# A change to a kernel

A Trainium2 kernel in Tile. Each change is traced through the code before it is run; then its result is given, and at the end why.

## The inputs

From the reference program:

~~~python
D_MODEL = 1024
BATCH = 1
SEQ = 128
DEPTH = 2
DEC_BATCH = 1
DEC_SEQ = 512
PAST_LEN = 128
GRID_W = 64
N_DIRS = 2
D_A = D_MODEL // 4
RW_HEAD = 64
H_A = D_A // RW_HEAD
LORA_W = 64
LORA_A = 64
LORA_G = 128
D_B = D_MODEL // 2
DIFF_DH = 64
H_B = D_B // (2 * DIFF_DH)
D_C = D_MODEL // 4
HY_ORDER = 2
HY_DIRS = 2
HY_BANDS = 16
HY_EMB = 1 + 2 * HY_BANDS
HY_FFN = 64
HY_TARGET = 1e-2
HY_SHORT_PCT = 0.3
HY_LONG_PCT = 1.5
D_FF = 4 * D_MODEL
ROPE_BASE = 10000.0
Q_BLOCK = 128
RMS_EPS = 1e-6
GN_EPS = 64e-5
COL_SIZES = (3 * D_A, 2 * LORA_W, 2 * LORA_A, LORA_G, D_B, D_B, D_B, 3 * D_C)
IN_COLS = sum(COL_SIZES)
kernel_name = 'hybrid_rwkv7_diffattn_hyena_dit_step'
_first_inputs = setup_inputs
_narrow_inputs = setup_inputs
~~~

The reference program's inputs, by name, type and shape:

~~~text
x_prompt: float32 [1, 128, 1024]
x_sample: float32 [1, 512, 1024]
state_rwkv: float32 [1, 2, 2, 4, 64, 64]
cache_k: float32 [1, 2, 128, 4, 2, 64]
cache_v: float32 [1, 2, 128, 4, 128]
c: float32 [1, 1024]
c_ctx: float32 [1024]
w_mod: float32 [2, 1024, 6144]
b_mod: float32 [2, 6144]
g_mix_pre: float32 [2, 1024]
g_mix_post: float32 [2, 1024]
g_ffn_pre: float32 [2, 1024]
g_ffn_post: float32 [2, 1024]
w_in: float32 [2, 1024, 3456]
rwkv_conv: float32 [2, 3, 768]
rwkv_w0: float32 [2, 2, 256]
rwkv_w2: float32 [2, 2, 64, 256]
rwkv_a0: float32 [2, 2, 256]
rwkv_a2: float32 [2, 2, 64, 256]
rwkv_g2: float32 [2, 128, 256]
rwkv_kk: float32 [2, 256]
rwkv_ka: float32 [2, 256]
rwkv_rk: float32 [2, 4, 64]
rwkv_ln_w: float32 [2, 256]
rwkv_ln_b: float32 [2, 256]
diff_lq1: float32 [2, 64]
diff_lk1: float32 [2, 64]
diff_lq2: float32 [2, 64]
diff_lk2: float32 [2, 64]
diff_subln: float32 [2, 128]
hy_conv_w: float32 [2, 3, 768]
hy_conv_b: float32 [2, 768]
hy_w1: float32 [2, 33, 64]
hy_b1: float32 [2, 64]
hy_freq: float32 [2, 64]
hy_w2: float32 [2, 64, 64]
hy_b2: float32 [2, 64]
hy_w3: float32 [2, 64, 1024]
hy_decay: float32 [2, 256]
hy_bias: float32 [2, 2, 256]
w_out: float32 [2, 1024, 1024]
w_ff1: float32 [2, 1024, 4096]
w_ff2: float32 [2, 4096, 1024]
~~~

## The kernel

This version passes the check below. Parts that the changes do not touch are left out, as marked.

~~~python
import math
from contextlib import ExitStack
import numpy as np
import concourse.bass as bass
import concourse.tile as tile
from concourse import mybir
F32 = mybir.dt.float32
F32R = mybir.dt.float32r
F16 = mybir.dt.float16
AF = mybir.ActivationFunctionType
ALU = mybir.AluOpType
AX = mybir.AxisListType
PSUM = bass.MemoryType.PSUM
P = 128
NL = 2
TL = 512
TC = 128
T = TL + TC
NT = T // P
D = 1024
KD = D // P
CW = math.exp(-0.5)
MAGIC = 1.5 * 2.0 ** 23
TWO_PI_HI = 6.28125
TWO_PI_LO = 2.0 * math.pi - 6.28125
V_GMP, V_GFP, V_RCONV, V_W0, V_A0, V_KK, V_KA, V_RK, V_LNW, V_LNB = 0, 8, 16, 34, 38, 42, 44, 46, 48, 50
V_HCONV, V_HCB, V_HBIAS, V_SUBLN, V_B1, V_FREQ, V_B2 = 52, 70, 76, 80, 81, 82, 83
NV = 84
def _round12(x):
    m, e = np.frexp(np.asarray(x, np.float64))
    return np.ldexp(np.rint(m * 4096.0) / 4096.0, e)
def _hl(c):
    h = _round12(c)
    return h.astype(np.float32), _round12(c - h).astype(np.float32)
def _consts():
# ... lines 36 to 41 left out
    tt, ss = s, t
# ... lines 43 to 64 left out
    cs = np.stack([np.tile(np.cos(ang), (2, 1)), np.tile(np.sin(ang) * sgn, (2, 1))], 1)
# ... lines 66 to 69 left out
        tl = np.linspace(0.0, 1.0, L, dtype=f32)[:, None]
# ... lines 71 to 87 left out
    def pack(ms):
        out = []
        for m in ms:
            h, l = _hl(m)
            for q in (h, l):
                out.append(q.reshape(-1, P, q.shape[1]).transpose(1, 0, 2).reshape(P, -1))
        return np.ascontiguousarray(np.stack(out, 1).reshape(P, -1))
# ... lines 95 to 99 left out
class Net:
    def __init__(self, ctx, tc, I, O, dbg=None, nl=NL):
        self.ctx, self.tc, self.nc, self.I, self.O = ctx, tc, tc.nc, I, O
        self.dbg = dbg or {}
        self.nl = nl
        self.n = 0
        self.rr = self.nff = 0
    def psum(self, c, **kw):
        for nm, n in kw.items():
            self.n += 1
            setattr(self, nm, c.enter_context(self.tc.tile_pool(name=f"{nm}_{self.n}", bufs=n, space=PSUM,
                                                                reuse_waits="tile")))
    def sb(self, c, name, bufs, side=None):
        self.n += 1
        kw = {} if side is None else {"side": side}
        return c.enter_context(self.tc.tile_pool(name=f"{name}_{self.n}", bufs=bufs, reuse_waits="tile", **kw))
    def t(self, pool, shape, dt=F32, tag=None, nm=None, bufs=None):
        self.n += 1
        nm = nm or tag
        kw = {} if bufs is None else {"bufs": bufs}
        return pool.tile(shape, dt, name=f"{nm}_{self.n}", tag=tag, **kw)
    def split(self, h, l, src, he="v", le="v"):
        self.copy(he, h, src)
        eng = {"v": self.nc.vector, "g": self.nc.gpsimd}[le]
        eng.tensor_tensor(out=l, in0=src, in1=h.bitcast(F32), op=ALU.subtract)
    def copy(self, e, out, in_):
        if e == "a":
            self.nc.scalar.copy(out, in_)
        elif e == "v":
            self.nc.vector.tensor_copy(out, in_)
        else:
            self.nc.gpsimd.tensor_copy(out, in_)
    def pairA(self, dt, nm):
        x = self.t(self.pA, [P, 2, T], dt, "A", nm)
        return x[:, 0], x[:, 1]
    def pb2(self, nm="b2"):
        return self.t(self.b2, [P, 2, 512], F32, "b2", nm)
    def phz(self, nm="hz"):
        return self.t(self.hz, [P, 2, 512], F32, "hz", nm)
    def pb1(self, nm="b1"):
        return self.t(self.b1, [P, 512], F32, "b1", nm)
    def pc1(self, nm="c1"):
        return self.t(self.c1, [P, 512], F32, "c1", nm)
    def tr(self, out, in_):
        self.nc.tensor.transpose(out, in_, self.ident)
    def mm3(self, out, a, b, first, last):
        nc = self.nc
        nc.tensor.matmul(out, a[0], b[0], start=first, stop=False)
        nc.tensor.matmul(out, a[0], b[1], start=False, stop=False)
        nc.tensor.matmul(out, a[1], b[0], start=False, stop=last)
    def hl_tiles(self, pool):
        if pool is None:
            return self.t(self.pwh, [P, 1024], F32R, "wh"), self.t(self.pwl, [P, 1024], F32R, "wl")
        return tuple(self.t(pool, [P, 1024], F32R, tg) for tg in ("sh", "sl"))
    def load_w(self, src, pool=None):
        nc = self.nc
        r = self.t(self.pwr, [P, 1024], F32, "wr")
        nc.sync.dma_start(r, src)
        h, l = self.hl_tiles(pool)
        self.rr += 1
        self.split(h, l, r, he="a" if self.rr % 2 else "v", le="g" if self.rr % 3 == 0 else "v")
        return h, l
    def col(self, i, n=1, p0=0, p1=P):
        return self.vec[p0:p1, i:i + n]
    def setup(self):
        nc, tc, ctx, I = self.nc, self.tc, self.ctx, self.I
        ep = lambda *a, **k: ctx.enter_context(tc.tile_pool(*a, **k))
        self.pc = ep(name="const", bufs=1)
        self.pl = ep(name="layer", bufs=2)
        self.pwr, self.pwh, self.pwl = ep(name="wr", bufs=3), ep(name="wh", bufs=2), ep(name="wl", bufs=2)
        self.pA = ep(name="A", bufs=8)
# ... lines 171 to 173 left out
        def cload(name, shape, dt=F32):
            x = self.t(pc, shape, dt, name)
            (nc.sync if dt == F32 else nc.gpsimd).dma_start(x, I["k_" + name])
            return x
# ... lines 178 to 201 left out
        nc, I = self.nc, self.I
        pl = self.pl
# ... lines 204 to 229 left out
        nc, I = self.nc, self.I
        ps = self.t(self.pm, [P, 512], F32, self.pmtag, "psmod")
# ... lines 232 to 258 left out
    def mt(self, pool, nm):
        return self.t(pool, [P, T], F32, "S", nm)[:, :512]
    def mod_cols(self, rows, js):
        ps = self.t(self.pm, [P, 512], F32, self.pmtag, "pscol")
        for a, j in enumerate(js):
            for q in range(4):
                o = (a * 4 + q) * 2
                self.nc.tensor.matmul(ps[:, o:o + 2], rows[:, q * P:(q + 1) * P], self.i2[:, j], start=True, stop=True)
        return ps[:, :16].rearrange("p (k c) -> p k c", c=2)
    def mod_scale(self, ps, gi, nm, vec):
        g = self.t(self.pl, [P, KD, 2], F32, nm)
        self.nc.vector.scalar_tensor_tensor(out=g, in0=ps, scalar=1.0,
                                            in1=vec[:, gi:gi + 8].unsqueeze(2).to_broadcast([P, KD, 2]),
                                            op0=ALU.add, op1=ALU.mult)
        return g
    def mod_shift(self, ps, nm):
        s = self.t(self.pl, [P, KD, 2], F32, nm)
        self.nc.vector.tensor_copy(s, ps)
        return s
    def mod_rows(self, rows, js):
        d = self.t(self.pd, [2, 1024], F32, f"grow{self.n}")
        for a, j in enumerate(js):
            self.nc.sync.dma_start(d[:, a * 512:a * 512 + 512], rows[32 * j:32 * j + 2])
        return d
    def mod_gate(self, d, pool):
        out = []
        for c in range(2):
            g = self.t(pool, [P, 1024], F32, f"gate{c}", bufs=1)
            self.nc.sync.dma_start(g, d[c:c + 1].partition_broadcast(P))
            out.append(g.rearrange("p (a b) -> p a b", a=2))
        return out
    def mods(self, l, pool):
        rs = []
        yield from self.mod_group(l, 0, pool, rs)
        self.S1 = self.mod_shift(self.mod_cols(rs[0], (0, 1)), "S1")
        self.G1 = self.mod_scale(self.mod_cols(rs[0], (2, 3)), V_GMP, "G1", self.vecs[l])
        yield
    def mods_late(self, l, pool, out):
        rs = []
        yield from self.mod_group(l, 1, pool, rs)
        d1 = self.mod_rows(rs[0], (0, 1))
        S2 = self.mod_shift(self.mod_cols(rs[0], (2, 3)), "S2")
        yield
        yield from self.mod_group(l, 2, pool, rs)
        G2 = self.mod_scale(self.mod_cols(rs[1], (0, 1)), V_GFP, "G2", self.vecs[l])
        d2 = self.mod_rows(rs[1], (2, 3))
        out += [d1, S2, G2, d2]
        yield
        if l + 1 < self.nl:
            yield from self.mods(l + 1, pool)
    def rstd(self, pool, ss, n, eps, shape, nm="rstd"):
        r = self.t(pool, shape, F32, nm + "m")
        self.nc.gpsimd.tensor_scalar(out=r, in0=ss, scalar1=1.0 / n, scalar2=eps, op0=ALU.mult, op1=ALU.add)
        o = self.t(pool, shape, F32, nm)
        self.nc.gpsimd.tensor_tensor(out=o, in0=r, in1=self.mhalf[:shape[0]].to_broadcast(shape), op=ALU.pow)
        return o
    def denseA(self, src, act, apart=False):
        h, l = self.load_w(src)
        ps = self.pb2("psA")
        def mm(k, i, a, b, hf):
            self.nc.tensor.matmul(ps[:, hf, :320], (h, l)[a][:, k * P:(k + 1) * P],
                                  act[b][k][:, hf * 320:hf * 320 + 320],
                                  start=k == 0 and i == 0, stop=k == KD - 1 and i == 2)
        parts = ((0, 0, 0), (1, 0, 1), (2, 1, 0))
        if apart:
            for hf in range(2):
                for k in range(KD):
                    for p in parts:
                        mm(k, *p, hf)
        else:
            for k in range(KD):
                for p in parts:
                    for hf in range(2):
                        mm(k, *p, hf)
        return ps[:, :, :320]
    def denseB(self, pss, srcs, act, order=None, need=None):
        n = len(srcs)
        order = order or range(n)
        for q, i in enumerate(order):
            for k in (2 * i, 2 * i + 1) if need else ():
                need(k)
            w = self.load_w(srcs[i])
            for j in range(NT):
                self.pairs(pss[j], w, act, i, j, q == 0, q == n - 1)
    def pairs(self, ps, w, act, i, j, first, last):
        for kk in range(2):
            k = 2 * i + kk
            a = (act[0][k][:, j * P:(j + 1) * P], act[1][k][:, j * P:(j + 1) * P])
            b = (w[0][:, kk * 512:kk * 512 + 512], w[1][:, kk * 512:kk * 512 + 512])
            self.mm3(ps, a, b, first and kk == 0, last and kk == 1)
    def five(self):
        return [self.pc1("psB") for _ in range(NT)]
    def dense_apart(self, ws, act):
        n = len(ws)
        for j in range(NT):
            ps = self.pc1("psD")
            for i in range(n):
                self.pairs(ps, ws[i], act, i, j, i == 0, i == n - 1)
            yield j, ps
    def ff_load(self, sa, px):
        w = {"raw": self.t(self.pwr, [P, 1024], F32, "wr", "ffa")}
        self.nc.sync.dma_start(w["raw"], sa)
        self.ff_split(w, w["raw"], ("B11", "B21"), px)
        return w
    def ff_split(self, w, x, nm, px):
        h, l = self.hl_tiles(None if self.nff % 2 else px)
        self.nff += 1
        self.split(h, l, x, "a", "v")
        for i, n in enumerate(nm):
            w[n] = (h[:, i * 512:i * 512 + 512], l[:, i * 512:i * 512 + 512])
    def ff_load_rest(self, w, sb, px):
        nc = self.nc
        a = w["raw"]
        b, t = (self.t(self.pwr, [P, 1024], F32, "wr", nm) for nm in ("ffb", "fft"))
        nc.sync.dma_start(b, sb)
        t4 = self.t(px, [P, 512], F32, "x4r", bufs=1)
        lo, hi = slice(0, 512), slice(512, 1024)
        sub = lambda o, x, y: nc.gpsimd.tensor_tensor(out=o, in0=x, in1=y, op=ALU.subtract)
        sub(t[:, hi], b[:, hi], b[:, lo])
        sub(b[:, lo], b[:, lo], a[:, lo])
        sub(t[:, lo], b[:, hi], b[:, lo])
        sub(t4, t[:, lo], a[:, hi])
        self.ff_split(w, b, ("T1", "B22"), px)
        self.ff_split(w, t, ("T2", "T3"), px)
        x = self.t(px, [P, 2, 512], F32R, "x4", bufs=1)
        self.split(x[:, 0], x[:, 1], t4, "a", "v")
        w["T4"] = (x[:, 0], x[:, 1])
    def ff_prod(self, w, a):
        ps = self.pc1("psF")[:, :320]
        for i in range(4):
            self.mm3(ps, [x[:, i * P:i * P + P] for x in w], a[i], i == 0, i == 3)
        return ps
    def ff_pair(self, w, A, tmp, out, early=False):
        nc = self.nc
        r = self.t(tmp, [P, 2, 2, 320], F32, "ym", "ffr")
        c11, c21, c12, c22 = r[:, 0, 0], r[:, 0, 1], r[:, 1, 0], r[:, 1, 1]
        add = lambda o, a, b, e=nc.vector, op=ALU.add: e.tensor_tensor(out=o, in0=a, in1=b, op=op)
        nc.scalar.copy(c12, self.ff_prod(w["B11"], A["A11"]))
        yield
        add(c11, c12, self.ff_prod(w["B21"], A["A12"]))
        yield
        if early:
            nc.scalar.activation(c21, self.ff_prod(w["T4"], A["A22"]), AF.Copy, scale=-1.0)
        nc.scalar.copy(c22, self.ff_prod(w["T1"], A["S1"]))
        add(c12, c12, self.ff_prod(w["T2"], A["S2"]))
        if early:
            add(c21, c21, c12, nc.gpsimd)
        p7 = self.ff_prod(w["T3"], A["S3"])
        add(c21, c21 if early else c12, p7)
        add(c12, c12, c22, nc.gpsimd)
        add(c22, c12, p7)
        add(c12, c12, self.ff_prod(w["B22"], A["S4"]))
        if not early:
            add(c21, c21, self.ff_prod(w["T4"], A["A22"]), op=ALU.subtract)
        for i, (h, l) in enumerate(out):
            x = r[:, i].rearrange("p a t -> p (a t)")
            nc.vector.scalar_tensor_tensor(out=x, in0=x, scalar=0.0, in1=x, op0=ALU.max, op1=ALU.mult)
            self.split(h, l, x, "a", "v")
        yield
    def ff_first(self, ys):
        A = {"A11": [], "A12": []}
        for y in ys:
            x = self.t(self.pA, [P, 2, 2, 320], F32R, "A", "ffA")
            self.split(x[:, 0], x[:, 1], y[:, :, :320], "a", "v")
            for b in range(2):
                A[("A11", "A12")[b]].append((x[:, 0, b], x[:, 1, b]))
        return A
    def ff_rest(self, ys, A, pool, tmp, parts):
        nc = self.nc
        v, g = nc.vector, nc.gpsimd
        tt = lambda e, o, a, b, op=ALU.subtract: e.tensor_tensor(out=o, in0=a, in1=b, op=op)
        for n in ("A22", "S1", "S2", "S3", "S4"):
            A[n] = []
        ts = {}
        for c0, c1, ks in parts:
            c = slice(c0, c1)
            for i in ks:
                y = ys[i]
                if i not in ts:
                    tl = lambda pl, tg: self.t(pl, [P, 2, 2, 320], F32R, tg, "ffS")
                    t1, t2 = (tl(*((pool, "Ax") if i < 2 else (self.pA, "A"))) for _ in range(2))
                    if i % 2 == 0:
                        t3 = tl(pool, "Ax")
                    ts[i] = (t1, t2, t3)
                    for n, x, q in (("A22", t2, 0), ("S1", t1, 0), ("S2", t1, 1), ("S3", t2, 1), ("S4", t3, i % 2)):
                        A[n].append((x[:, 0, q], x[:, 1, q]))
                t1, t2, t3 = ts[i]
                s = self.t(tmp, [P, 4, 320], F32, "f", "ffs")
                a11, a12 = y[:, 0, c0:c1], y[:, 1, c0:c1]
                a21, a22 = y[:, 0, 320 + c0:320 + c1], y[:, 1, 320 + c0:320 + c1]
                self.split(t2[:, 0, 0, c], t2[:, 1, 0, c], a22, "a", "v")
                tt(v, s[:, 0, c], a21, a22, ALU.add)
                tt(v, s[:, 1, c], s[:, 0, c], a11)
                tt(g, s[:, 2, c], a11, a21)
                tt(g, s[:, 3, c], a12, s[:, 1, c])
                self.split(t1[:, 0, :, c], t1[:, 1, :, c], s[:, :2, c], "a", "v")
                self.split(t2[:, 0, 1, c], t2[:, 1, 1, c], s[:, 2, c], "a", "v")
                self.split(t3[:, 0, i % 2, c], t3[:, 1, i % 2, c], s[:, 3, c], "a", "v")
            yield
    def conv(self, u, w0, step, out, bias=None):
        nc = self.nc
        wm, wc, wp = (self.col(w0 + j * step) for j in range(3))
        if bias is None:
            nc.scalar.activation(out, u, AF.Copy, scale=wc)
        else:
            nc.scalar.activation(out, u, AF.Identity, scale=wc, bias=bias)
        for a, b in ((0, TL), (TL, T)):
            nc.vector.scalar_tensor_tensor(out=out[:, a + 1:b], in0=u[:, a:b - 1], scalar=wm, in1=out[:, a + 1:b],
                                           op0=ALU.mult, op1=ALU.add)
            nc.vector.scalar_tensor_tensor(out=out[:, a:b - 1], in0=u[:, a + 1:b], scalar=wp, in1=out[:, a:b - 1],
                                           op0=ALU.mult, op1=ALU.add)
    def h2(self, x):
        return x.rearrange("p (h n) -> p h n", h=2)
    def mm640(self, lhsT, rhs, parts=P):
        ps = self.phz("ps640")
        pairs = lhsT if isinstance(lhsT, list) else [(lhsT, rhs)]
        for hf in range(2):
            for i, (a, b) in enumerate(pairs):
                self.nc.tensor.matmul(ps[:parts, hf, :320], a, b[:, hf * 320:hf * 320 + 320],
                                      start=i == 0, stop=i == len(pairs) - 1)
        return ps[:parts, :, :320]
    def headscale(self, pool, sq, n, eps, fn):
        nc = self.nc
        ps = self.pb1("pshs")
        for j in range(NT):
            nc.tensor.matmul(ps[:, 2 * j:2 * j + 2], sq[:, j * P:(j + 1) * P], self.hsum, start=True, stop=True)
        m = self.t(pool, [P, 2 * NT], F32, "hsm")
        nc.vector.tensor_scalar(out=m, in0=ps[:, :2 * NT], scalar1=1.0 / n, scalar2=eps, op0=ALU.mult, op1=ALU.add)
# ... lines 487 to 491 left out
        for a, b in ((0, 384), (384, T)):
            ps = self.pb1("pshb")
            for j in range(a, b, P):
                self.tr(ps[:, j - a:j - a + P], rb[:, j:j + P])
            fn(slice(a, b), ps[:, :b - a])
            yield
    def attention(self, l, pool, head, fill):
# ... lines 499 to 502 left out
        for n in range(len(todo) + 2):
            if n < len(todo):
                h, j = todo[n]
                if j == 0:
                    head = nxt
                    self.at_v(l, h, head)
                    head["yb"] = self.t(pool, [P, T], F32, "yb", bufs=1)
                if j == 2 and h < 3:
                    nxt = self.at_head(l, h + 1)
                units.append({"j": j, "h": h, "head": head})
            for k, f in enumerate(stages):
                if 0 <= n - k < len(todo):
                    f(units[n - k], pool)
            if n >= 16:
                next(fill, None)
        for _ in fill:
            pass
    def at_tile(self, nm):
        return self.t(self.pA, [P, 2, T], F32, "A", nm)
    def at_head(self, l, h):
        nc, I = self.nc, self.I
# ... lines 524 to 530 left out
        for m in range(2):
            r = slice(64 * m, 64 * m + 64)
            nc.sync.dma_start(qp[r, m, TL:], self.Qd[h][r, TL:])
        for isq in range(2):
# ... lines 535 to 539 left out
            if isq:
                for m in range(2):
                    r = slice(64 * m, 64 * m + 64)
                    nc.vector.tensor_tensor(out=qp[r, m, :TL], in0=u[r], in1=sh[r], op=ALU.add)
            else:
                nc.vector.tensor_tensor(out=kr[:, :TL], in0=u, in1=sh, op=ALU.add)
        return {"kr": kr, "qp": qp}
    def at_v(self, l, h, head):
        vt = self.at_tile("vt").rearrange("p a t -> p (a t)")[:, :(NT + 1) * P].rearrange("p (j t) -> p j t", t=P)
        hs = slice(h * P, (h + 1) * P)
        self.nc.sync.dma_start(vt[:, :NT], self.Vd[:, :, hs])
        self.nc.sync.dma_start(vt[:, NT], self.I["cache_v"][l][:, hs])
        head["vt"] = vt
    def at_scores(self, u, pool):
        nc, H, j = self.nc, u["head"], u["j"]
        lat = j < 4
        nk = u["nk"] = T if lat else TC
        pm = []
        s = self.t(pool, [P, 2], F32, "asum")
        for m in range(2):
            q = H["qp"][:, m, j * P:(j + 1) * P]
            ps = self.t(self.pss, [P, 1024], F32, "pss")
            if lat:
                nc.tensor.matmul(ps[:, :TL], q, H["kr"][:, :TL], start=True, stop=True)
                nc.tensor.matmul(ps[:, TL:T], q, H["kr"][:, TL:T], start=True, stop=True)
            else:
                nc.tensor.matmul(ps[:, :TC], q, H["kr"][:, T:T + TC], start=True, stop=True)
            mn = self.t(pool, [P, 1], F32, "amin")
            nc.vector.tensor_reduce(out=mn, in_=ps[:, :nk], axis=AX.X, op=ALU.min)
# ... lines 569 to 597 left out
        on = self.t(pool, [P, P], F32, "aon")
        ss = self.t(pool, [P, 1], F32, "ass")
        nc.scalar.activation(on, o, AF.Square, accum_out=ss)
# ... lines 601 to 610 left out
    def emit_mix(self, pool, mix, k):
        if k < 2:
            x = self.rw[k]["mix"]
            mix[0][k], mix[1][k] = x[:, 0], x[:, 1]
            return
        y = self.t(self.pwr, [P, 1024], F32, "wr", "ym")[:, :T]
        self.nc.sync.dma_start(y, self.Yd[k])
        x = self.t(pool, [P, 2, T], F32R, "M", bufs=6)
        self.split(x[:, 0], x[:, 1], y, "a", "g" if k % 3 == 2 else "v")
        mix[0][k], mix[1][k] = x[:, 0], x[:, 1]
        if "mix" in self.dbg:
            self.nc.sync.dma_start(self.dbg["mix"][k], y)
    @staticmethod
    def weave(*gens, back=None):
        gens = list(gens)
        while gens:
            for g in list(gens):
                try:
                    next(g)
                except StopIteration:
                    gens.remove(g)
            if back is not None:
                next(back, None)
    @staticmethod
    def mesh(*gens):
        gens = list(gens)
        while gens:
            for g in list(gens):
                try:
                    next(g)
                    yield
                except StopIteration:
                    gens.remove(g)
    @staticmethod
    def chain(*gens):
        for g in gens:
            yield from g
    def rw_operands(self, l, ur, pool, tmp):
        nc, I = self.nc, self.I
# ... lines 650 to 663 left out
        nc.scalar.activation(ug, ug0, AF.Tanh, scale=0.5)
        nc.vector.tensor_scalar(out=ug, in0=ug, scalar1=0.5, scalar2=0.5, op0=ALU.mult, op1=ALU.add)
        S = lambda nm: self.t(ptmp, [P, T], F32, "S", nm)
        self.rw = [{"ug": ug, "g2": g2} for _ in range(2)]
        def pair(nm):
            self.npair += 1
            if self.npair > 10:
                return self.t(self.pA, [P, 2, T], F32, "A", nm)
            return self.t(self.pA2, [P, 2, T], F32, "A2", nm)
        def start(p):
            w = self.rw[p]
            r, k, v = (ur[2 * i + p] for i in range(3))
            s = S("ksq")
            nc.scalar.activation(s, k, AF.Square, scale=self.col(V_KK + p))
            kk = S("kk")
            vt = self.t(pk, [P, T], F32, "vt")
            w.update(r=r, k=k, v=v, kk=kk, kds=self.t(pk, [P, T], F32, "bon"),
                     vt=vt.rearrange("p (j t) -> p j t", j=NT), s=[None] * 2, done=set())
            yield from self.headscale(psm, s, 0.25, 4e-12, lambda sl, bc: nc.vector.scalar_tensor_tensor(
                out=kk[:, sl], in0=k[:, sl], scalar=self.col(V_KK + p), in1=bc, op0=ALU.mult, op1=ALU.mult))
            yield from self.tokmajor(vt, v)
        def prep(p):
            return [self.rw_prep(l, p, d, self.rw[p], uw, ua, w2, a2, smask, S, pair, prw, psm) for d in range(2)]
        def tail(p):
            w = self.rw[p]
            toks = [pair("tok") for _ in range(2)]
            for d, tok in enumerate(toks):
                w["s"][d]["tok"] = tok.rearrange("p q (j t) -> p q j t", j=NT)
                for q in range(2):
                    yield from self.tokmajor(tok[:, q], w["s"][d]["BK"][:, q].rearrange("p j t -> p (j t)"))
            kds = w["bon"] = w["kds"]
            nc.vector.scalar_tensor_tensor(out=kds, in0=w["r"], scalar=self.col(V_RK + p), in1=kds,
                                           op0=ALU.mult, op1=ALU.mult)
            yield from self.each640([(self.bones, kds)], lambda sl, ps: nc.vector.tensor_tensor(
                out=kds[:, sl], in0=w["v"][:, sl], in1=ps, op=ALU.mult))
# ... lines 699 to 708 left out
        def groups(p):
            ss = self.rw[p]["s"]
            g = [{"ent": [(ss[d], j) for j in ss[d]["order"][a:a + 2]]} for a in (0, 2) for d in range(2)]
            return g + [{"ent": [(ss[0], 4), (ss[1], 4)]}]
# ... lines 713 to 720 left out
        def one_dir(p, Gs, d):
            for G, idx in ((Gs[d], (0, 1)), (Gs[2 + d], (0, 1)), (Gs[4], (d,))):
                while "tf" not in G:
                    yield
                yield from self.rw_states(l, p, G, idx, w_[p]["vt"], w_[p]["y5"], w_[p]["done"], pool)
            ready[p] += 1
        def finish_when(p):
            while ready[p] < 2:
                yield
            yield from finish(p)
        def inv_at(g, tick):
            for _ in range(tick):
                yield
            yield from g
# ... lines 735 to 760 left out
        for _ in back:
            pass
    def each640(self, pairs, fn):
        for hf in range(2):
            sl = slice(hf * 320, hf * 320 + 320)
            ps = self.pb1("ps640")[:, :320]
            for i, (a, b) in enumerate(pairs):
                self.nc.tensor.matmul(ps, a, b[:, sl], start=i == 0, stop=i == len(pairs) - 1)
            fn(sl, ps)
            yield
    def rw_prep(self, l, p, d, w, tw, ua, w2, a2, smask, S, pair, pool, psm):
        nc, I = self.nc, self.I
# ... lines 773 to 784 left out
        L = S("L")
# ... lines 786 to 799 left out
        ZR = pair("ZR")
        Z, R = ZR[:, 0], ZR[:, 1]
        nc.scalar.activation(R, Lc, AF.Exp, scale=-CW)
        pend = self.t(pool, [P, NT], F32, "pend", bufs=4)
        nc.vector.tensor_copy(pend, v5(R)[:, :, end])
        nc.scalar.activation(Z, sw, AF.Exp, scale=-CW)
        pi = L
        nc.scalar.activation(pi, Lc, AF.Exp, scale=CW)
# ... lines 808 to 810 left out
        BK = pair("BK")
# ... lines 812 to 834 left out
    def tokmajor(self, out, src):
        for a, b in ((0, 384), (384, T)):
            ps = self.pb1("pstr")
            for j in range(a, b, P):
                self.tr(ps[:, j - a:j - a + P], src[:, j:j + P])
            self.nc.scalar.copy(out[:, a:b], ps[:, :b - a])
            yield
    def bank4(self, pool, tag):
        return self.t(pool, [P, 512], F32, tag).rearrange("p (u t) -> p u t", u=4)
    def rw_inverse(self, G, pG, pool, ci):
# ... lines 845 to 871 left out
        H = lambda nm, bufs, dt=F16: self.t(pG, [P, 4, P], dt, nm, bufs=bufs)
# ... lines 873 to 881 left out
        ps = self.bank4(self.px, "px")
# ... lines 883 to 906 left out
        ps = self.bank4(self.px, "px")
# ... lines 908 to 911 left out
        ps = self.bank4(self.px, "px")
# ... lines 913 to 917 left out
    def rw_states(self, l, p, G, idx, vt, yacc, done, pool):
        nc, O = self.nc, self.O
        gb, gk, tf = G["gb"], G["gk"], G["tf"]
        for i in idx:
# ... lines 922 to 932 left out
            X = self.t(pool, [P, P], F32, "sX")
# ... lines 934 to 938 left out
            SA = self.t(pool, [P, P], F32, "sA")
# ... lines 940 to 976 left out
    def sinp(self, pool, out, x, shape):
        nc = self.nc
        q = self.t(pool, shape, F32, "hs", "hq")
        nc.vector.tensor_scalar(out=q, in0=x, scalar1=1.0 / (2.0 * math.pi), scalar2=MAGIC, op0=ALU.mult, op1=ALU.add)
        nc.vector.tensor_scalar(out=q, in0=q, scalar1=-MAGIC, scalar2=None, op0=ALU.add)
        nc.vector.scalar_tensor_tensor(out=x, in0=q, scalar=-TWO_PI_HI, in1=x, op0=ALU.mult, op1=ALU.add)
        nc.vector.scalar_tensor_tensor(out=x, in0=q, scalar=-TWO_PI_LO, in1=x, op0=ALU.mult, op1=ALU.add)
        nc.vector.tensor_scalar(out=x, in0=x, scalar1=3.14159250, scalar2=-3.14159250, op0=ALU.min, op1=ALU.max)
        nc.scalar.activation(out, x, AF.Sin)
    def filter_nets(self, tp):
        nc, I = self.nc, self.I
# ... lines 988 to 1024 left out
    def filter_spectra(self, l, f, tp):
# ... lines 1026 to 1028 left out
        for o in range(2):
# ... lines 1030 to 1056 left out
            for cs, op in enumerate((ALU.add, ALU.subtract)):
# ... lines 1058 to 1065 left out
                F = self.t(tp, [P, 2, 512], F32, "hF", bufs=1)
# ... lines 1067 to 1089 left out
    def cload(self, pool, shape, src, tag, bufs):
        x = self.t(pool, shape, F32R, tag, bufs=bufs)
        self.nc.gpsimd.dma_start(x, src)
        return x
    def hyena_consts(self, pool):
        f = [self.cload(pool, [P, 1024], self.I["k_dftf"][:, i * 1024:(i + 1) * 1024], f"dftf{i}", 1) for i in range(4)]
        f = [x.rearrange("p (q k c) -> p q k c", q=2, k=2) for x in f]
        self.dftf = {(par, cs): f[2 * par + cs] for par in range(2) for cs in range(2)}
        c = self.cload(pool, [P, 1024], self.I["k_dftc"], "dftc", 1)
        self.dftc = c.rearrange("p (s q c) -> p s q c", s=4, q=2)
    def dft_piece(self, pool, src, par, cs):
        i = par * 2 + cs
        x = self.cload(pool, [P, 1024], self.I[src][:, i * 1024:(i + 1) * 1024], "dft", 4)
        return x.rearrange("p (q k c) -> p q k c", q=2, k=2)
    def long_conv(self, l, o, z, gate, pool, last=False):
        nc = self.nc
        nrm = self.nrm[l]
        H = lambda dt, nm: self.t(pool, [P, 512], dt, "H", nm, bufs=13)
        c2 = lambda x: x.rearrange("p (a c) -> p a c", c=256)
        F = []
# ... lines 1110 to 1129 left out
        Z = []
# ... lines 1131 to 1147 left out
        ps = self.pb1("psz")
# ... lines 1149 to 1152 left out
        def cmul(zr, zi, fr, fi, w):
            t1, t2, t3 = (c2(H(F32, "cm"))[:, :w] for _ in range(3))
            nc.vector.tensor_tensor(out=t1, in0=zr, in1=fr, op=ALU.mult)
            nc.gpsimd.tensor_tensor(out=t2, in0=zi, in1=fi, op=ALU.mult)
            nc.vector.tensor_tensor(out=t1, in0=t1, in1=t2, op=ALU.subtract)
            nc.vector.tensor_tensor(out=t3, in0=zr, in1=fi, op=ALU.mult)
            nc.gpsimd.tensor_tensor(out=zi, in0=zi, in1=fr, op=ALU.mult)
            nc.vector.tensor_tensor(out=t3, in0=t3, in1=zi, op=ALU.add)
            return t1, t3
        fm = [F[cs][:, :1024].rearrange("p (m f c) -> p m f c", m=2, f=2) for cs in range(2)]
        ym = [cmul(c2(Z[0][m]), c2(Z[1][m]), fm[0][:, m], fm[1][:, m], 2) for m in range(2)]
# ... lines 1164 to 1205 left out
    def hyena(self, l, x, pool):
        c = self.cload(pool, [P, 1024], self.I["k_dftc"], "dftc", 1)
        self.dftc = c.rearrange("p (s q c) -> p s q c", s=4, q=2)
        z1 = self.long_conv(l, 0, x[4:6], x[0:2], pool)
        z2 = self.long_conv(l, 1, z1, x[2:4], pool, True)
        for ct in range(2):
            self.nc.sync.dma_start(self.Yd[6 + ct], z2[ct])
# ... lines 1213 to 1226 left out
    def norm_tok(self, x, out, pool, junk=None):
        nc = self.nc
        ss = self.t(pool, [P, 1], F32, "ss")
        nc.scalar.activation(out if junk is None else junk, x, AF.Square, accum_out=ss)
        r = self.rstd(pool, ss, D, 1e-6, [P, 1])
        nc.vector.tensor_scalar(out=out, in0=x, scalar1=r, scalar2=None, op0=ALU.mult)
    def act_tiles(self):
        x = [self.t(self.pA, [P, 2, T], F32R, "A", f"act{k}") for k in range(KD)]
        return [y[:, 0] for y in x], [y[:, 1] for y in x]
    def norm_raw(self, xn, j0, j1, G, S, ys):
        nc = self.nc
        a, b = j0 * P, j1 * P
        for i in range(4):
            for q in range(2):
                k = i + 4 * q
                y = ys[i][:, q]
                ps = self.pb1("pstr")
                for j in range(j0, j1):
                    self.tr(ps[:, j * P - a:j * P - a + P], xn[j][:, k * P:(k + 1) * P])
                c = int(j0 == 4)
                if c and q:
                    nc.vector.tensor_scalar(out=y[:, a:b], in0=ps[:, :b - a], scalar1=G[:, k, c:c + 1],
                                            scalar2=S[:, k, c:c + 1], op0=ALU.mult, op1=ALU.add)
                else:
                    nc.scalar.activation(y[:, a:b], ps[:, :b - a], AF.Identity, scale=G[:, k, c:c + 1],
                                         bias=S[:, k, c:c + 1])
    def norm_feat(self, xn, j0, j1, G, S, act, pool, two=False):
        nc = self.nc
        a, b = j0 * P, j1 * P
# ... lines 1256 to 1267 left out
    def prologue(self, xsrc, setup):
# ... lines 1269 to 1271 left out
            ph = self.sb(c, "hf", 2, "right")
# ... lines 1273 to 1294 left out
        return act
    def column(self, l, i, act, out, apart=False, scale=1.0):
        ps = self.denseA(self.I["w_in"][l, i], act, apart)
        self.nc.scalar.activation(self.h2(out), ps, AF.Copy, scale=scale)
        if "u" in self.dbg:
            self.nc.sync.dma_start(self.dbg["u"][i], out)
    def hyena_rwkv_columns(self, l, act, pR, ph, stack):
        hx = []
        for i in range(6):
# ... lines 1304 to 1306 left out
            self.conv(u, V_HCONV + i, 6, x, bias=self.col(V_HCB + i))
            hx.append(x)
        self.hyena(l, hx, self.sb(stack, "hy", 1))
        ur = [None] * 9
        for i in (6, 7, 8, 0, 2, 4, 1, 3, 5):
# ... lines 1312 to 1320 left out
    def qkv_columns(self, l, act, pv):
        nc, I, O = self.nc, self.I, self.O
        for h in range(4):
            for i in (4 + h, h):
                u = self.t(self.pS, [P, T], F32, "S")
                self.column(l, i, act, u, scale=-0.125 if i < 4 else 1.0)
                nc.sync.dma_start(self.Qd[i], u)
                if i >= 4:
# ... lines 1329 to 1342 left out
    def layer(self, l, act, xsrc, xdst):
        nc, tc, I, O = self.nc, self.tc, self.I, self.O
        self.vec = self.vecs[l]
        last = l == self.nl - 1
        self.nlam, self.slw, self.omka, self.hb, self.hka = self.sm[l]
        dram = lambda nm, shape: self.t(self.pd, shape, F32, f"{nm}{l}")
        self.Yd = [dram(f"mix{i}_", [P, T]) for i in range(KD)]
        self.Qd = [dram(f"qk{i}_", [P, T]) for i in range(8)]
# ... lines 1351 to 1353 left out
        cR, c = ExitStack(), ExitStack()
        self.pS = self.sb(c, "q", 4, "right")
        pR = self.sb(cR, "ur", 9, "right")
        with ExitStack() as c1:
            self.psum(c1, b2=2, hz=1)
            with ExitStack() as ch:
                ur = self.hyena_rwkv_columns(l, act, pR, self.sb(ch, "hx", 1), ch)
            self.pA2 = self.sb(c, "ra", 10)
            prw = self.sb(c, "rw", 2)
            pk = self.sb(c, "rk", 2)
            ptmp, psm = self.sb(cR, "rt", 7, "right"), self.sb(cR, "rv", 2, "right")
            for _ in self.rw_operands(l, ur, (pk, prw), (ptmp, psm)):
                pass
            head0 = self.qkv_columns(l, act, ptmp)
        cR.close()
        prs, prg = self.sb(c, "rs", 2, "right"), self.sb(c, "rg", 2, "right")
        with ExitStack() as ca:
            self.psum(ca, pss=2, pst=1, pso=1)
            self.attention(l, self.sb(ca, "at", 2), head0, self.rw_begin(prs, prg))
        with c:
            self.psum(c, px=3, pq=2, pm=1)
            self.pmtag = "pm"
            self.rw_scan(l, prs, prg, self.sb(c, "rf", 1), self.mods_late(l, self.pS, late))
        d1, S2, G2, d2 = late
        with ExitStack() as c0:
            self.psum(c0, c1=6)
            pacc = self.sb(c0, "acc", 1, "right")
            acc = [self.t(pacc, [P, D], F32, f"acc{j}") for j in range(NT)]
            pm = self.sb(c0, "nm", 2, "right")
            pwx = self.sb(c0, "wx", 2, "right")
            with ExitStack() as c:
                pM = self.sb(c, "M", 1)
                pw = self.sb(c, "w4", 2)
                px = self.sb(c, "x", 3)
                gate = self.mod_gate(d1, px)
                mix = [[None] * KD, [None] * KD]
                pss = self.five()
                self.denseB(pss, [I["w_out"][l, 0, i] for i in range(4)], mix, (1, 2, 3, 0),
                            lambda k: self.emit_mix(pM, mix, k))
                for j in range(NT):
                    self.copy("a", acc[j][:, :512], pss[j])
                ws = [self.load_w(I["w_out"][l, 1, i], pw if i < 2 else None) for i in range(4)]
                for j, ps in self.dense_apart(ws, mix):
                    x = self.t(px, [P, D], F32, "x")
                    nc.sync.dma_start(x, xsrc[j])
                    self.postnorm([acc[j][:, :512], ps], x, gate[j == 4], pm)
                    nc.sync.dma_start(x1d[j], x)
                    if "x1" in self.dbg:
                        nc.sync.dma_start(self.dbg["x1"][j], x)
                    self.norm_tok(x, acc[j], pm)
                    if j == 2:
                        ys = [self.t(self.pA, [P, 2, T], F32, "A", "yr") if i < 2 else
                              self.t(pm, [P, 2, T], F32, "ym", "yr") for i in range(4)]
                        self.norm_raw(acc, 0, 3, G2, S2, ys)
                        A = self.ff_first(ys)
            cx = ExitStack()
            pax = self.sb(cx, "Ax", 6, "right")
            pf = self.sb(c0, "f", 8)
            wsrc = lambda p: (I["w_ff1"][l, 2 * p], I["w_ff1"][l, 2 * p + 1])
            fresh = lambda: [self.t(pf, [P, 2, T], F32R, "f") for _ in range(2)]
            parts = lambda fs: [(x[:, 0], x[:, 1]) for x in fs]
            for ch in range(4):
                f = []
                if ch == 0:
                    f = [fresh(), fresh()]
                    w = [self.ff_load(wsrc(0)[0], pwx)]
                    self.ff_load_rest(w[0], wsrc(0)[1], pwx)
                    w.append(self.ff_load(wsrc(1)[0], pwx))
                    g = [self.ff_pair(w[p], A, pm, parts(f[p]), True) for p in range(2)]
                    for _ in range(2):
                        for x in g:
                            next(x)
                    rest = self.ff_rest(ys, A, pax, pf, ((0, 192, (0, 1, 2)), (192, 320, (0, 1, 2)), (0, 320, (3,))))
                    self.norm_raw(acc, 3, 4, G2, S2, ys)
                    next(rest)
                    self.norm_raw(acc, 4, 5, G2, S2, ys)
                    for _ in rest:
                        pass
                    self.ff_load_rest(w[1], wsrc(1)[1], pwx)
                    for x in g:
                        for _ in x:
                            pass
                for p in range(len(f), 4):
                    f.append(fresh())
                    q = 4 * ch + p
                    w = self.ff_load(wsrc(q)[0], pwx)
                    self.ff_load_rest(w, wsrc(q)[1], pwx)
                    for _ in self.ff_pair(w, A, pm, parts(f[p])):
                        pass
                fs = [x for y in f for x in y]
                fh, fl = [x[:, 0] for x in fs], [x[:, 1] for x in fs]
                if ch == 3:
                    cx.close()
                    px = self.sb(c0, "x", 2, "right")
                    gate = self.mod_gate(d2, px)
                for hf in range(2):
                    src = [I["w_ff2"][l, ch, hf, i] for i in range(4)]
                    hs = slice(hf * 512, hf * 512 + 512)
                    if ch < 3 or hf == 0:
                        pss = self.five()
                        self.denseB(pss, src, (fh, fl))
                        for j in range(NT):
                            if ch == 0:
                                self.copy("a", acc[j][:, hs], pss[j])
                            else:
                                nc.vector.tensor_tensor(out=acc[j][:, hs], in0=pss[j], in1=acc[j][:, hs], op=ALU.add)
            if not last:
                act = self.act_tiles()
            ws = [self.load_w(x, pwx if i < 2 else px) for i, x in enumerate(src)]
            for j, ps in self.dense_apart(ws, (fh, fl)):
                x = self.t(px, [P, D], F32, "x")
                nc.sync.dma_start(x, x1d[j])
                a = acc[j][:, 512:]
                nc.vector.tensor_tensor(out=a, in0=ps, in1=a, op=ALU.add)
                self.postnorm([acc[j][:, :512], a], x, gate[j == 4], pm)
                nc.sync.dma_start(xdst[j], x)
                if not last:
                    self.norm_tok(x, acc[j], pm)
                    if j == 2:
                        self.norm_feat(acc, 0, 3, self.G1, self.S1, act, pm)
            if not last:
                self.norm_feat(acc, 3, 5, self.G1, self.S1, act, pm)
        return act
    def run(self):
        setup = self.setup()
        next(setup)
        x0 = self.I["x"]
        xs = [x0] + [self.t(self.pd, [NT, P, D], F32, f"x2_{l}") for l in range(self.nl - 1)] + [self.O["y"]]
        self.Fd = [self.t(self.pd, [2, 2, P, 1280], F32, f"spec{l}") for l in range(self.nl)]
        act = self.prologue(x0, setup)
        for l in range(self.nl):
            act = self.layer(l, act, xs[l], xs[l + 1])
_COLS_A = list(range(1152, 2176)) + list(range(0, 1152)) + list(range(2688, 3456))
def _arrays(inp):
    A = np.ascontiguousarray
# ... lines 1489 to 1504 left out
    def cols(x):
        return x.reshape(NL, -1, P).transpose(0, 2, 1)
    def pad(x):
        return np.concatenate([x, np.zeros_like(x)], 1)[:, :, None]
# ... lines 1509 to 1528 left out
_OUTS = {"y": (NT, P, D), "stT": (NL, 2, 2, P, 64), "ck": (NL, 4, P, P), "cv": (NL, P, 512)}
def _results(o):
    y = o["y"].reshape(T, D)
    st = o["stT"].reshape(NL, 2, 4, 64, 64).transpose(0, 1, 2, 4, 3)[None]
    ck = o["ck"].reshape(NL, 4, 2, 64, P).transpose(0, 4, 1, 2, 3)[None]
    cv = o["cv"].reshape(NL, P, 4, P)[None]
    A = np.ascontiguousarray
    return A(y[None, TL:]), A(y[None, :TL]), A(st), A(ck), A(cv)
def kernel(**inputs):
    import concourse.bacc as bacc
    from concourse.bass_utils import run_bass_kernel_spmd
    arrays = _arrays(inputs)
    nc = bacc.Bacc("TRN2", target_bir_lowering=False, num_devices=1)
    I = {k: nc.dram_tensor(f"in_{k}_dram", v.shape, mybir.dt.from_np(v.dtype), kind="ExternalInput").ap()
         for k, v in arrays.items()}
    O = {k: nc.dram_tensor(f"out_{k}_dram", s, F32, kind="ExternalOutput").ap() for k, s in _OUTS.items()}
    with tile.TileContext(nc, schedule_with_timeline_sim=True) as tc, ExitStack() as ctx:
        Net(ctx, tc, I, O).run()
    r = run_bass_kernel_spmd(nc, [{f"in_{k}_dram": v for k, v in arrays.items()}], core_ids=[0])
    return _results({k: r.results[0][f"out_{k}_dram"] for k in _OUTS})
~~~

## The check

Each version is built for the chip and then run in the instruction-level simulator with its race detector on. The run must end, and the outputs must be finite and agree with the reference within bounds. A version can fail by a data race, a semaphore race, a deadlock, NaN or inf, wrong values, a read of memory that it has not written, or a refusal by the build. The simulator fills memory that was never written with NaN and refuses most reads of bytes that still belong to an earlier tile. Tile gives a tile its slot at its first write; tiles of one tag take their slots in the order in which the code first writes them, while other ready work may be reordered; a deadlock over slots is found when the kernel is built. The race detector takes semaphore waits and drains, with what follows from them, as order. Queue order serves between TensorE's matmuls and transposes, except in the row-tile case below; on another engine it does not order a compute instruction's write after an earlier compute instruction's read, whatever the distance. It also counts as data races, when nothing orders them, two engines on one PSUM bank and 32-partition quadrant, reads included; two matmuls from different row tiles of one tiling mode into one bank and quadrant; and two Pool instructions in which different Q7 cores both read or both write the same 16 partitions, the cores being counted from each operand's start partition. A wait on an engine's compute instruction covers its earlier compute instructions. Most reads of SBUF or PSUM bytes last written under another tensor's name are refused, padding included.

## Change 1, to the kernel above

~~~diff
--- before.py
+++ after.py
@@ -388,33 +388,44 @@
         for i in range(4):
             self.mm3(ps, [x[:, i * P:i * P + P] for x in w], a[i], i == 0, i == 3)
         return ps
-    def ff_pair(self, w, A, tmp, out, early=False):
+    def ff_plain(self, sa, sb, px, A, tmp, f):
+        nc = self.nc
+        w = [self.load_w(x, px) for x in (sa, sb)]
+        w = [[(h[:, q:q + 512], l[:, q:q + 512]) for q in (0, 512)] for h, l in w]
+        yield
+        r = self.t(tmp, [P, 2, 2, 320], F32, "f", "ffr")
+        for hf in range(2):
+            for c in range(2):
+                ps = self.pc1("psF")[:, :320]
+                for q in range(2):
+                    for i in range(4):
+                        self.mm3(ps, [x[:, i * P:i * P + P] for x in w[c][q]], A[("A11", "A12", "A21", "A22")[2 * hf + q]][i],
+                                 q == 0 and i == 0, q == 1 and i == 3)
+                nc.scalar.activation(r[:, c, hf], ps, AF.Relu)
+            yield
+        f += [self.t(tmp, [P, 2, T], F32R, "f") for _ in range(2)]
+        self.ff_square(r, [(x[:, 0], x[:, 1]) for x in f])
+        yield
+    def ff_square(self, r, out):
+        for i, (h, l) in enumerate(out):
+            x = r[:, i].rearrange("p a t -> p (a t)")
+            self.nc.vector.scalar_tensor_tensor(out=x, in0=x, scalar=0.0, in1=x, op0=ALU.max, op1=ALU.mult)
+            self.split(h, l, x, "a", "v")
+    def ff_pair(self, w, A, tmp, out):
         nc = self.nc
         r = self.t(tmp, [P, 2, 2, 320], F32, "ym", "ffr")
         c11, c21, c12, c22 = r[:, 0, 0], r[:, 0, 1], r[:, 1, 0], r[:, 1, 1]
         add = lambda o, a, b, e=nc.vector, op=ALU.add: e.tensor_tensor(out=o, in0=a, in1=b, op=op)
         nc.scalar.copy(c12, self.ff_prod(w["B11"], A["A11"]))
-        yield
         add(c11, c12, self.ff_prod(w["B21"], A["A12"]))
-        yield
-        if early:
-            nc.scalar.activation(c21, self.ff_prod(w["T4"], A["A22"]), AF.Copy, scale=-1.0)
         nc.scalar.copy(c22, self.ff_prod(w["T1"], A["S1"]))
         add(c12, c12, self.ff_prod(w["T2"], A["S2"]))
-        if early:
-            add(c21, c21, c12, nc.gpsimd)
-        p7 = self.ff_prod(w["T3"], A["S3"])
-        add(c21, c21 if early else c12, p7)
+        add(c21, c12, self.ff_prod(w["T3"], A["S3"]))
         add(c12, c12, c22, nc.gpsimd)
-        add(c22, c12, p7)
+        add(c22, c21, c22, nc.gpsimd)
         add(c12, c12, self.ff_prod(w["B22"], A["S4"]))
-        if not early:
-            add(c21, c21, self.ff_prod(w["T4"], A["A22"]), op=ALU.subtract)
-        for i, (h, l) in enumerate(out):
-            x = r[:, i].rearrange("p a t -> p (a t)")
-            nc.vector.scalar_tensor_tensor(out=x, in0=x, scalar=0.0, in1=x, op0=ALU.max, op1=ALU.mult)
-            self.split(h, l, x, "a", "v")
-        yield
+        add(c21, c21, self.ff_prod(w["T4"], A["A22"]), op=ALU.subtract)
+        self.ff_square(r, out)
     def ff_first(self, ys):
         A = {"A11": [], "A12": []}
         for y in ys:
@@ -423,38 +434,40 @@
             for b in range(2):
                 A[("A11", "A12")[b]].append((x[:, 0, b], x[:, 1, b]))
         return A
-    def ff_rest(self, ys, A, pool, tmp, parts):
+    def ff_rest(self, ys, A, pool, tmp):
         nc = self.nc
         v, g = nc.vector, nc.gpsimd
         tt = lambda e, o, a, b, op=ALU.subtract: e.tensor_tensor(out=o, in0=a, in1=b, op=op)
-        for n in ("A22", "S1", "S2", "S3", "S4"):
+        tl = lambda pl, tg: self.t(pl, [P, 2, 2, 320], F32R, tg, "ffS")
+        for n in ("A21", "A22", "S1", "S2", "S3", "S4"):
             A[n] = []
-        ts = {}
-        for c0, c1, ks in parts:
-            c = slice(c0, c1)
-            for i in ks:
-                y = ys[i]
-                if i not in ts:
-                    tl = lambda pl, tg: self.t(pl, [P, 2, 2, 320], F32R, tg, "ffS")
-                    t1, t2 = (tl(*((pool, "Ax") if i < 2 else (self.pA, "A"))) for _ in range(2))
-                    if i % 2 == 0:
-                        t3 = tl(pool, "Ax")
-                    ts[i] = (t1, t2, t3)
-                    for n, x, q in (("A22", t2, 0), ("S1", t1, 0), ("S2", t1, 1), ("S3", t2, 1), ("S4", t3, i % 2)):
-                        A[n].append((x[:, 0, q], x[:, 1, q]))
-                t1, t2, t3 = ts[i]
-                s = self.t(tmp, [P, 4, 320], F32, "f", "ffs")
-                a11, a12 = y[:, 0, c0:c1], y[:, 1, c0:c1]
-                a21, a22 = y[:, 0, 320 + c0:320 + c1], y[:, 1, 320 + c0:320 + c1]
-                self.split(t2[:, 0, 0, c], t2[:, 1, 0, c], a22, "a", "v")
-                tt(v, s[:, 0, c], a21, a22, ALU.add)
-                tt(v, s[:, 1, c], s[:, 0, c], a11)
-                tt(g, s[:, 2, c], a11, a21)
-                tt(g, s[:, 3, c], a12, s[:, 1, c])
-                self.split(t1[:, 0, :, c], t1[:, 1, :, c], s[:, :2, c], "a", "v")
-                self.split(t2[:, 0, 1, c], t2[:, 1, 1, c], s[:, 2, c], "a", "v")
-                self.split(t3[:, 0, i % 2, c], t3[:, 1, i % 2, c], s[:, 3, c], "a", "v")
-            yield
+        t2s = []
+        for i, y in enumerate(ys):
+            if i % 2 == 0:
+                t0 = tl(tmp, "f")
+            x, t2 = t0[:, :, i % 2], tl(pool, "Ax")
+            t2s.append(t2)
+            self.split(x[:, 0], x[:, 1], y[:, 0, 320:], "a", "v")
+            self.split(t2[:, 0, 0], t2[:, 1, 0], y[:, 1, 320:], "a", "v")
+            A["A21"].append((x[:, 0], x[:, 1]))
+            A["A22"].append((t2[:, 0, 0], t2[:, 1, 0]))
+        yield
+        for i, y in enumerate(ys):
+            t1, t2 = tl(self.pA, "A"), t2s[i]
+            if i % 2 == 0:
+                t3 = tl(pool, "Ax")
+            s = self.t(tmp, [P, 4, 320], F32, "f", "ffs")
+            a11, a21, a12, a22 = y[:, 0, :320], y[:, 0, 320:], y[:, 1, :320], y[:, 1, 320:]
+            tt(v, s[:, 0], a21, a22, ALU.add)
+            tt(v, s[:, 1], s[:, 0], a11)
+            tt(g, s[:, 2], a11, a21)
+            tt(g, s[:, 3], a12, s[:, 1])
+            self.split(t1[:, 0], t1[:, 1], s[:, :2], "a", "v")
+            self.split(t2[:, 0, 1], t2[:, 1, 1], s[:, 2], "a", "v")
+            self.split(t3[:, 0, i % 2], t3[:, 1, i % 2], s[:, 3], "a", "v")
+            for n, x, q in (("S1", t1, 0), ("S2", t1, 1), ("S3", t2, 1), ("S4", t3, i % 2)):
+                A[n].append((x[:, 0, q], x[:, 1, q]))
+        yield
     def conv(self, u, w0, step, out, bias=None):
         nc = self.nc
         wm, wc, wp = (self.col(w0 + j * step) for j in range(3))
@@ -1415,31 +1428,26 @@
             for ch in range(4):
                 f = []
                 if ch == 0:
-                    f = [fresh(), fresh()]
-                    w = [self.ff_load(wsrc(0)[0], pwx)]
-                    self.ff_load_rest(w[0], wsrc(0)[1], pwx)
-                    w.append(self.ff_load(wsrc(1)[0], pwx))
-                    g = [self.ff_pair(w[p], A, pm, parts(f[p]), True) for p in range(2)]
+                    f = [[], []]
+                    g = [self.ff_plain(*wsrc(p), (pwx, None)[p], A, pf, f[p]) for p in range(2)]
                     for _ in range(2):
                         for x in g:
                             next(x)
-                    rest = self.ff_rest(ys, A, pax, pf, ((0, 192, (0, 1, 2)), (192, 320, (0, 1, 2)), (0, 320, (3,))))
+                    rest = self.ff_rest(ys, A, pax, pf)
                     self.norm_raw(acc, 3, 4, G2, S2, ys)
+                    self.norm_raw(acc, 4, 5, G2, S2, ys)
                     next(rest)
-                    self.norm_raw(acc, 4, 5, G2, S2, ys)
-                    for _ in rest:
+                    for _ in g[0]:
                         pass
-                    self.ff_load_rest(w[1], wsrc(1)[1], pwx)
-                    for x in g:
-                        for _ in x:
-                            pass
+                    next(rest)
+                    for _ in g[1]:
+                        pass
                 for p in range(len(f), 4):
                     f.append(fresh())
                     q = 4 * ch + p
                     w = self.ff_load(wsrc(q)[0], pwx)
                     self.ff_load_rest(w, wsrc(q)[1], pwx)
-                    for _ in self.ff_pair(w, A, pm, parts(f[p])):
-                        pass
+                    self.ff_pair(w, A, pm, parts(f[p]))
                 fs = [x for y in f for x in y]
                 fh, fl = [x[:, 0] for x in fs], [x[:, 1] for x in fs]
                 if ch == 3:
~~~

### Trace

1. The diff, hunk by hunk.
- Hunk 1a adds `ff_plain`, a generator: two `load_w` calls (tags "wr", then "sh"/"sl" in `pwx` or "wh"/"wl"), a tile `r` [P,2,2,320] F32 of tag "f" in `pf`, four `pc1` groups read by ScalarE Relu, two output tiles of tag "f". It reads `A["A11"]`, `A["A12"]`, `A["A21"]`, `A["A22"]`.
- Hunk 1b adds `ff_square`, the old tail of `ff_pair`.
- Hunk 1c makes `ff_pair` a plain function, drops `early` and `p7`, and moves `c22` to `add(c22, c21, c22, nc.gpsimd)`.
- Hunk 2 splits `ff_rest` into two phases: A21 in two `t0` tiles (tag "f"), four `t2` (tag "Ax"), then four `t1` (tag "A"), two `t3` ("Ax"), four `s` ("f").
- Hunk 3 changes the driving order for `ch == 0` and calls `ff_pair` directly.

2. Generator stepping. `for _ in range(2): for x in g: next(x)`. Trip 1 runs each `ff_plain` to the first `yield`, after the loads. Trip 2 takes `r` and runs `hf = 0`, with keys index `2*0+q`, so A11 and A12, both filled by `ff_first`. `next(rest)` then fills A21 and A22 before `for _ in g[0]` runs `hf = 1` with indices 2 and 3. `f += [...]` extends the caller's list in place, so `f[0]` and `f[1]` hold two tiles each when `fs` is built. `ff_rest` has two yields and gets two `next` calls. No key is missing.

3. Values in `ff_plain`. The old code gives `c11 = B11·A11 + B21·A12`, with B11, B21 the halves of `sa`. The new `c = 0, hf = 0` group sums `w[0][0]·A11 + w[0][1]·A12` into `r[:, 0, 0]`, the same. `c21 = r[:, 0, 1]` is `w[0][0]·A21 + w[0][1]·A22`, with `a21 = y[:, 0, 320:]` and `a22 = y[:, 1, 320:]`. `c = 1` uses `sb`, whose upper half is B22 in `ff_split(w, b, ("T1", "B22"))`. `start` is set only at `q == 0 and i == 0`, and each group has its own `psF` tile. Relu followed by `max(x,0)·x` gives relu squared. The layout agrees.

4. Values in `ff_pair`. With P1 = B11·A11, P5 = T1·S1, P6 = T2·S2, P7 = T3·S3: old `c22 = (P1+P6+P5) + P7`. New: `c21 = P1+P6+P7`, then `c12 = c12 + c22`, then `c22 = c21 + c22 = P1+P6+P7+P5`. The subtraction of T4·A22 from `c21` comes after that read, on the tile `r`, whose accesses Tile orders with its own semaphores. The Trainium skill, "GPSIMD Engine Reference", states that GPSIMD has no PSUM access; the new GPSIMD add has only slices of `r` in SBUF as operands, all from partition 0. Legal and equal.

5. Written before read. `y[:, q, 320:384]` comes from `norm_raw(acc, 0, 3, ...)`, 384:512 from `(3, 4)`, 512:640 from `(4, 5)`; all three precede `next(rest)`. `t2[:, :, 1]` is written in phase 2 before `ff_pair` reads S3. Every read has its writer.

6. Weight slots. `g[0]` takes two "sh" and two "sl" in `pwx` (`bufs` 2); `g[1]` takes two "wh" and two "wl" (2 each). Both fit. Their last readers are the `hf = 1` matmuls, so later loads queue behind those.

7. Tag "Ax", 6 slots: four `t2` and two `t3` make 6, as before (2 + 2 + 2). Enough.

8. Tag "f", 8 slots, in write order: r0, r1 (2), t0a, t0b (4), f0a, f0b (6), then r0 is free after its `ff_square`. Next come s0..s3, then f1a, f1b. Both `t0` are held until `g[1]`'s `hf = 1`, and r1 until its `ff_square`. With r1, t0a, t0b, f0a, f0b live, 3 slots remain for the `s` tiles, so s3 needs one of s0..s2 released. After `g[1]`, four are live, and `p = 2, 3` add four: 8. The count holds provided each `s` can finish, which depends on `t1`.

9. Tag "A", `ep(name="A", bufs=8)`. What is live at `ch == 0`? At `j == 2` of the `w_out` loop: `ys[0]`, `ys[1]` come from `self.pA` (`if i < 2`), and `ff_first` takes four `ffA` tiles: 6. The `ffA` tiles hold A11 and A12, read by every `ff_pair` through `ch == 3`.
- Old code: `t1, t2` came from `pA` only for `i >= 2`. For i = 2: two tiles, total 8. Part three, `(0, 320, (3,))`, came after `ys[0]` and `ys[1]` had their last reads in part two, so i = 3 took their slots.
- New code: `tl(self.pA, "A")` for every i. t1_0 is the 7th, t1_1 the 8th. t1_2 needs a free slot: `ys[0]` is last read by the four `tt` of i = 0, which write s0. t1_3 takes the slot of `ys[1]` after the `tt` of i = 1. Is there a cycle? s0, s1 get slots among the three or two free "f" slots without any `t1`. s2 is read into t1_2, which waits only for `ys[0]`. s3 can take the slot of s0, whose readers write t1_0, `t2s[0]` and t3, all with slots. The final count is 4 + 4 = 8, and no wait points backwards.

10. Tag "ym" in `pm`, 2 slots: `ys[2]`, `ys[3]` hold both. The old `early` pairs wrote `r` under this tag. Now the first "ym" `r` is at `p = 2`, after phase 2 has read `ys[2]` and `ys[3]` for the last time. That eases the tag. `norm_feat` and `postnorm` are left out.

11. PSUM tag "c1", 6 slots. Each `psF` of `ff_plain` is read once by ScalarE and released, given that `r0` and `r1` get slots at once in the new pool `pf`. Removing the second read of `p7` leaves one reader per bank. `norm_raw` calls `self.pb1`, whose pool `b1` is set in lines left out; the number of such calls is unchanged. One question remains: `pf` is opened on the left after the block with `pM`, `pw`, `px` closes, so r0 reuses their bytes. Its first write waits for the `w_out` loop, which needs "c1" slots for j = 3, 4. Those `psD` tiles are first written before any `psF` in code order, so they are served first and no cycle forms.

12. Space. All "f" tiles are 5120 bytes per partition (2·2·320·4, 4·320·4, 2·640·4). No tag or `bufs` is added; "x4r" and "x4" are still used at `p = 2`. No growth.

13. Tolerance. Two pairs move from the seven-product form to the direct sum with the same high/low split, which should lose no accuracy.

14. Weighing. No fault was followed to a failure. The riskiest new access is the first write of t1_2 and t1_3 into the full tag "A", closed by the last reads of `ys[0]` and `ys[1]` in `tt(g, s[:, 3], a12, s[:, 1])` of trips i = 0 and 1, which need no later slot. A slot deadlock is the remaining risk, since "A", "Ax" and "f" all run at their limits. The version is expected to pass.

Verdict before the run: it passes the check (chance of passing: 80 in 100).

### Result

The version passed the check.

## Why change 1 passed

A near version deadlocked:

~~~text
DeadlockException: Deadlock detected!
Tile ffr_1947_7873 (needed by I-7899, InstActivation from kernel.py::404) is waiting for a slot of tag 'ym' of pool 'nm_1800' (bufs=2); all of that tag's slots are held by yr_1889_7678, yr_1890_7679.
Tile wh_1997_8231 (needed by I-8233, InstTensorCopy from kernel.py::127) is waiting for a slot of tag 'wh' of pool 'wh' (bufs=2); all of that tag's slots are held by wh_1942_7863, wh_1945_7869.
Tile psF_1977_8107 (needed by I-8108, InstMatmult from kernel.py::147) is waiting for a slot of tag 'c1' of pool 'c1_1793' (bufs=6); all of that tag's slots are held by psF_1948_7874, psF_1949_7900, psF_1951_7927, psF_1952_7953, psF_1975_8049, psF_1976_8075.
[cut]
~~~

From that version to this one:

~~~diff
--- before.py
+++ after.py
@@ -389,10 +389,10 @@
             self.mm3(ps, [x[:, i * P:i * P + P] for x in w], a[i], i == 0, i == 3)
         return ps
-    def ff_plain(self, sa, sb, px, A, tmp, out):
+    def ff_plain(self, sa, sb, px, A, tmp, f):
         nc = self.nc
         w = [self.load_w(x, px) for x in (sa, sb)]
         w = [[(h[:, q:q + 512], l[:, q:q + 512]) for q in (0, 512)] for h, l in w]
         yield
-        r = self.t(tmp, [P, 2, 2, 320], F32, "ym", "ffr")
+        r = self.t(tmp, [P, 2, 2, 320], F32, "f", "ffr")
         for hf in range(2):
             for c in range(2):
@@ -404,5 +404,6 @@
                 nc.scalar.activation(r[:, c, hf], ps, AF.Relu)
             yield
-        self.ff_square(r, out)
+        f += [self.t(tmp, [P, 2, T], F32R, "f") for _ in range(2)]
+        self.ff_square(r, [(x[:, 0], x[:, 1]) for x in f])
         yield
     def ff_square(self, r, out):
@@ -1428,6 +1429,6 @@
                 f = []
                 if ch == 0:
-                    f = [fresh(), fresh()]
-                    g = [self.ff_plain(*wsrc(p), (pwx, None)[p], A, pm, parts(f[p])) for p in range(2)]
+                    f = [[], []]
+                    g = [self.ff_plain(*wsrc(p), (pwx, None)[p], A, pf, f[p]) for p in range(2)]
                     for _ in range(2):
                         for x in g:
@@ -1437,8 +1438,9 @@
                     self.norm_raw(acc, 4, 5, G2, S2, ys)
                     next(rest)
-                    for x in g:
-                        for _ in x:
-                            pass
+                    for _ in g[0]:
+                        pass
                     next(rest)
+                    for _ in g[1]:
+                        pass
                 for p in range(len(f), 4):
                     f.append(fresh())
~~~

The change holds because `ff_plain` takes its scratch tile `r` from tag "f" of `pf`, which has 8 slots: `r = self.t(tmp, [P, 2, 2, 320], F32, "f", "ffr")`, with `pf` passed by the caller.

The near version took `r` under tag "ym" of `pm`, which has 2 slots. The message shows `ffr_1947_7873`, needed by I-7899, an InstActivation, waiting for a 'ym' slot while `yr_1889_7678` and `yr_1890_7679` hold both. By the code these are `ys[2]` and `ys[3]`, last read in the second phase of `ff_rest`.

Without `r` the Relu cannot empty any `psF` bank. Six `psF` tiles therefore hold all of 'c1', and `psF_1977_8107` waits. The message is cut before the cycle closes. The printed lines close it: the near version runs both generators to their end before the second `next(rest)`. The `s` tiles, whose `tt` lines make the last reads of `ys[2]` and `ys[3]`, therefore come in tag "f" after the output tiles that `ff_square` writes from `r`, and tiles of one tag are first written in code order.

The rule is Tile's: a slot is given at a tile's first write and freed after its last access, read or write. The message supplies the holders. In the old passing kernel, `r` under "ym" was first written by the `early` pairs before `ff_rest` and still built; there all the `s` tiles of `ff_rest` precede the pairs' output tiles in tag "f", so the last reads of `ys[2]` and `ys[3]` did not wait on `r`.

Under "f", r0 and r1 take the first two slots. The live count peaks at 8. No chip run is shown.

The trace in hindsight. Steps 8, 10 and 11 decided it: `r` gets an "f" slot at once, and the first "ym" `r` follows the last reads of `ys[2]` and `ys[3]`. Step 14 ranked tag "A" as the riskiest access; the near version failed on "ym".

Step 11 says `b1` "is set in lines left out". The printed `self.psum(c0, c1=6)` sets only `c1` in this scope, so the pool that `pb1` draws from was assumed, not traced. Step 10 did not explain how the old "ym" use built.

The result settles the doubts about slots in "A", "Ax" and "f" (8, 6, 8) and step 13's tolerance, at the build and in the simulator only.

To carry over. When a scratch tile that drains PSUM is written earlier in a reordered schedule, list the live holders of its tag at that first write. Check that their last readers do not wait on the drain or on the PSUM slots it frees.
